# Modulated mixed-layer network with convolution, attention and a linear recurrence

A Trainium2 kernel in raw Bass, and a series of changes to it. Each change is traced through the code, then its result is given.

The host code builds `plan`, a list of weight-slab stages, norms and special steps, and every engine but Pool walks that same list, some of it in hardware loops made by `sweep`. Sync loads weight slabs into the two halves of `raw`, the Scalar and Vector engines split them into `w_hi` and `w_lo`, and the Tensor engine multiplies them into PSUM bank pairs that the Scalar and Vector engines evacuate. Beside this, Pool takes modulation weights in 256-column blocks (Sync loads the first eight) and multiplies them into `modprod`; the Scalar engine's `sum_products` reduces each product into `modcol`, from which norms and gates take their columns. Ordering between engines is by semaphores, many of whose thresholds are running totals such as `s.g0`, `s.e0` and `s.m0`, computed once over the whole plan.

## The inputs

The reference program's inputs, by name, type and shape:

~~~text
x: float32 [1, 256, 1024]
c: float32 [1, 1024]
ctx: float32 [1, 256, 1024]
c_ctx: float32 [1024]
w_ada: float32 [2, 1024, 6144]
b_ada: float32 [2, 6144]
norm1_g: float32 [2, 1024]
w_in: float32 [2, 1024, 4608]
conv_dw: float32 [2, 31, 512]
conv_dw_b: float32 [2, 512]
conv_ln_g: float32 [2, 512]
conv_ln_b: float32 [2, 512]
w_conv_out: float32 [2, 512, 1024]
na_rpb: float32 [2, 8, 15, 31]
w_na_out: float32 [2, 512, 1024]
w_out: float32 [2, 1024, 1024]
norm2_g: float32 [2, 1024]
w_up: float32 [2, 1024, 5632]
ffn_dw: float32 [2, 3, 5632]
ffn_dw_b: float32 [2, 5632]
w_down: float32 [2, 2816, 1024]
final_norm_g: float32 [1024]
c_2: float32 [1, 1024]
mod_w_2: float32 [2, 1024, 9216]
mod_b_2: float32 [2, 9216]
norm_g_2: float32 [2, 3, 1024]
ffn_w_gu_2: float32 [2, 2, 1024, 5632]
ffn_w_down_2: float32 [2, 2, 2816, 1024]
sb_w_qkv_2: float32 [1, 1024, 3072]
sb_w_o_2: float32 [1, 1024, 1024]
lru_w_in_2: float32 [1, 1024, 2560]
lru_conv_w_2: float32 [1, 4, 1280]
lru_conv_b_2: float32 [1, 1280]
lru_w_r_2: float32 [1, 10, 128, 128]
lru_b_r_2: float32 [1, 1280]
lru_w_i_2: float32 [1, 10, 128, 128]
lru_b_i_2: float32 [1, 1280]
lru_lambda_2: float32 [1, 1280]
lru_w_out_2: float32 [1, 1280, 1024]
final_norm_g_2: float32 [1024]
~~~

## The kernel

This version passes the check below. Parts that the changes do not touch are left out, as marked.

~~~python
from contextlib import ExitStack
from dataclasses import dataclass
import numpy as np
import concourse.bass as bass
from concourse import mybir
P = 128
D = 1024
T = 256
DC = D // P
GRID_W = 64
CONV_C, CONV_K = 4, 31
PAD = CONV_K // 2
UW = T + 2 * PAD + 2
HD = 64
NA_H, NA_C = 8, 4
SB_H = 16
FC = 22
FA = 12
RC = 10
SLAB = 16 * P
CONV_PIECES = 11
LN_AT = 6
HALF = SLAB // 2
EPS = 1e-6
N_MOD_A, N_MOD_B = 6 * D // 256, 9 * D // 256
N_MOD = 2 * N_MOD_A + 2 * N_MOD_B
N_FIRST = 8
N_DOUBLE = N_MOD_A + 8
SERIES = 10
F32 = mybir.dt.float32
F32R = mybir.dt.float32r
ALU = mybir.AluOpType
ACT = mybir.ActivationFunctionType
RADD = bass.bass_isa.ReduceOp.add
AXX = mybir.AxisListType.X
# ... lines 36 to 48 left out
PCOL, NPARAM = param_columns()
TCOL = {"ident": (0, 128), "ones": (128, 128), "ntri": (256, 128), "nones": (384, 128), "cos": (512, 256),
        "sin": (768, 256)}
NTAB = 1024
NMASK = 768
# ... lines 54 to 69 left out
def build(nc, a):
    plan = []
    def stage(kind, src, width, bodies, **kw):
        src = src if isinstance(src, tuple) else (src, src)
        width = width if isinstance(width, tuple) else (width, width)
        plan.append(("slabs", Stage(kind, src, width, bodies, **kw)))
    def norm(x, kind, l, v, need, dest="h"):
        plan.append(("norm", dict(x=x, kind=kind, l=l, v=v, need=need, dest=dest)))
    def layer_a(l, x):
        dbl = l == 0 and x == "ctx"
        norm(x, "a", l, 0, l * N_MOD_A + 8)
        stage("glu", a[f"w_glu{l}"], SLAB, 2, mods=1)
        rope = x == "x"
        qk = "qr" if rope else "q"
        stage(qk, a[f"w_q{l}"], SLAB, 1, mods=1, arg=dict(dst="q", rope=rope, scale=HD ** -0.5, conv=(l, 0, 2)))
        stage(qk, a[f"w_k{l}"], SLAB, 1, mods=1, arg=dict(dst="k" if rope else "kc", rope=rope, scale=1.0, conv=(l, 2, 4)))
        stage("v", a[f"w_v{l}"], SLAB, 1, mods=1, arg=dict(dst="v" if rope else "vc", conv=(l, 4, 6), heads=NA_H))
        stage("gate", a[f"w_gate{l}"], SLAB, 4, mods=1, arg=dict(l=l, ctx=x == "ctx"))
        stage("merge", a[f"w_merge{l}"], SLAB, 2, mods=1)
        stage("out", a[f"w_out{l}"], SLAB, 2, mods=1 + l,
              arg=dict(x=x, kind="a", l=l, v=2, need=l * N_MOD_A + 12))
        norm(x, "a", l, 3, l * N_MOD_A + 20)
        stage("upa", a[f"w_up{l}"], SLAB, FC // 2, mods=1, arg=dict(l=l))
        for part in range(2):
            stage("down", a[f"w_down{l}{part}"], (FA, FC - FA)[part] * P, 4, kc=(FA, FC - FA)[part], mods=0 if dbl else 1,
                  arg=dict(x=x, kind="a", l=l, v=5, need=(l + 1) * N_MOD_A, part=part))
    def ffn_b(l, f, sub, mods):
        base = 2 * N_MOD_A + l * N_MOD_B + 12 * sub
        norm("x", "b", l, 3 * sub, base + 8)
        stage("upb", a[f"w_gu{l}{f}"], SLAB, FC // 2, mods=mods[0])
        for part in range(2):
            stage("down", a[f"w_dn{l}{f}{part}"], (FA, FC - FA)[part] * P, 4, kc=(FA, FC - FA)[part], mods=mods[1 + part],
                  arg=dict(x="x", kind="b", l=l, v=3 * sub + 2, need=base + 12, part=part, half=True))
    layer_a(0, "ctx")
    layer_a(0, "x")
    norm("ctx", "a", 1, 0, N_MOD_A + 8)
    stage("q", a["w_k1"], SLAB, 1, mods=1, arg=dict(dst="kc", rope=False, scale=1.0, conv=None))
    stage("v", a["w_v1"], SLAB, 1, mods=2, arg=dict(dst="vc", conv=None, heads=NA_H))
    layer_a(1, "x")
    norm("x", "fa", 0, 0, 0, dest="x")
    ffn_b(0, 0, 0, (1, 1, 1))
    norm("x", "b", 0, 3, 2 * N_MOD_A + 20)
    stage("q", a["w_sbq"], SLAB, 2, arg=dict(dst="sbq", rope=False, scale=HD ** -0.5, conv=None))
    stage("q", a["w_sbk"], SLAB, 2, arg=dict(dst="sbk", rope=False, scale=1.0, conv=None))
    stage("v", a["w_sbv"], SLAB, 2, arg=dict(dst="sbv", conv=None, heads=SB_H))
    plan.append(("stick", {}))
    stage("out", a["w_sbo"], SLAB, 2, arg=dict(x="x", kind="b", l=0, v=5, need=2 * N_MOD_A + 24))
    ffn_b(0, 1, 2, (0, 0, 0))
    ffn_b(1, 0, 0, (0, 0, 0))
    norm("x", "b", 1, 3, 2 * N_MOD_A + N_MOD_B + 20)
    stage("lin", a["w_lin"], SLAB, RC // 2)
    stage("lgate", a["w_lg"], 2 * P, RC // 2, kc=1)
    plan.append(("lru", {}))
    stage("down", a["w_lout"], RC * P, 4, kc=RC,
          arg=dict(x="x", kind="b", l=1, v=5, need=2 * N_MOD_A + N_MOD_B + 24, part=2))
    ffn_b(1, 1, 2, (0, 0, 0))
    norm("x", "fb", 0, 0, 0, dest="y")
    g = xn = 0
    m = N_FIRST
    n_out, last_entry, n_attn = 0, None, 0
    of_kind, seen, before, n_h, n_bias, had_x = {}, {}, None, 0, 0, False
    for what, s in plan:
        if what == "slabs":
            s.g0, s.m0, s.e0, s.x0 = g, m, of_kind.get(s.kind, 0), xn
            n = 2 * s.bodies
            g += n
            m += s.mods * s.bodies
            of_kind[s.kind] = s.e0 + n
            if s.kind == "gate":
                s.arg.update(i=n_attn, n_bias=n_bias, had=dict(of_kind))
                n_attn += 1
                n_bias += not s.arg["ctx"]
            if s.kind == "out":
                xn += 2 * n
            if s.kind == "down":
                xn += n
            if before is not None:
                before.nxt = s
            before = s
        else:
            s["i"] = seen.get(what, 0)
            seen[what] = s["i"] + 1
            s["x0"] = xn
            s["had"] = dict(of_kind)
            if what == "norm":
                s["ih"], s["outs"] = n_h, n_out
                n_out += s["dest"] != "h"
                what1, s1 = last_entry if last_entry else ("", None)
                s["fused"] = what1 == "slabs" and s1.kind in ("out", "down") and s1.arg["x"] == s["x"] and s1.kind
                if s["fused"]:
                    s1.norm_i = s["i"]
                n_h += s["dest"] == "h"
                s["first_x"] = s["x"] == "x" and not had_x
                had_x = had_x or s["x"] == "x"
        if what == "slabs" and last_entry and last_entry[0] == "norm":
            s.after = last_entry[1]
        last_entry = (what, s)
    n_mod = m
    assert n_mod <= N_MOD
    first = next(s for what, s in plan if what == "slabs")
    with ExitStack() as ctx:
        def sb(name, shape, dt=F32):
            return ctx.enter_context(nc.sbuf_tensor(name, shape, dt))
        def sem(name):
            return ctx.enter_context(nc.semaphore(name))
        raw = sb("raw", [P, 2, SLAB])
        w_hi = sb("w_hi", [P, 2, SLAB], F32R)
        w_lo = sb("w_lo", [P, 2, SLAB], F32R)
        res = {"x": sb("x_res", [P, DC, T]), "ctx": sb("ctx_res", [P, DC, T])}
        h_hi = sb("h_hi", [P, DC, T], F32R)
        h_lo = sb("h_lo", [P, DC, T], F32R)
        e_at = -(-nc.sbuf_base // 32) * 32
        e_both = sb("e_both", [P, 2, FC, T], F32R)
# ... lines 183 to 185 left out
        modprod = sb("modprod", [P, 2, D])
        cact = sb("cact", [P, 2, D])
        modcol = sb("modcol", [P, 2, 2 * N_MOD])
        par = sb("par", [P, NPARAM])
# ... lines 190 to 227 left out
        pb = [ctx.enter_context(nc.psum_tensor(f"bank_pair{k}", [P, 2, 512], F32)) for k in range(2)]
        ps_t = ctx.enter_context(nc.psum_tensor("ps_t", [P, 2, 512], F32))
        ps_o = ctx.enter_context(nc.psum_tensor("ps_o", [P, 2, 512], F32))
        def pcol(name, k=0, n=1):
            at = PCOL[name][0] + k
            return par[:, at:at + n]
# ... lines 234 to 274 left out
        def sweep(eng, s, body):
            n = s.bodies
            if n <= 3 or s.kind == "lgate":
                for b in range(n):
                    body(b, b == 0, b == n - 1)
            else:
                body(0, True, False)
                with eng.Fori(1, n - 1) as b:
                    body(b, False, False)
                body(n - 1, False, True)
# ... lines 285 to 297 left out
        def wait_up(eng, s, value):
            if not isinstance(value, int) or value > 0:
                eng.wait_ge(s, value)
        @block.sync
        def _(sp):
            sp.dma_start(cact[:, 1, :], a["vectors"][:, D:2 * D]).then_inc(vec_in[1], 16)
            for k in range(6):
                sp.dma_start(mod_first[k], a["w_mod"][k].rearrange("p (c k) -> p c k", c=2)).then_inc(first_in[k], 16)
                if k == 0:
                    sp.dma_start(cact[:, 0, :], a["vectors"][:, 0:D]).then_inc(vec_in[0], 16)
                if k == 1:
                    sp.dma_start(res["ctx"][:], a["ctx"]).then_inc(setup_in[2], 16)
                if k == 3:
                    sp.dma_start(tab[:], a["tables"]).then_inc(setup_in[1], 16)
                    sp.dma_start(par[:], a["params"]).then_inc(setup_in[0], 16)
            def load(s, b, p):
                g = s.g0 + 2 * b + p
                wait_up(sp, lo_ready, 2 * g - 2)
                j = 2 * b + p
                sp.dma_start(raw[:, p, 0:s.width[p]], s.src[p][j]).then_inc(raw_in[p], 16)
            for k in (6, 7):
                sp.wait_ge(mod_mul, 2 * (k - 5))
                sp.wait_ge(mod_ctx_done, 2 * (k - 5))
                sp.dma_start(mod_first[k - 6], a["w_mod"][k].rearrange("p (c k) -> p c k", c=2))\
                  .then_inc(first_in[k], 16)
            load(first, 0, 0)
            load(first, 0, 1)
            for what, s in plan:
                if what == "norm" and s["kind"] == "fa":
                    sp.wait_ge(att_max, NA_H * n_attn)
                    sp.dma_start(masks, a["masks"]).then_inc(masks_in, 16)
                if what != "slabs":
                    continue
                def body(b, is_first, last, s=s):
                    for p in range(2):
                        if not (s is first and is_first):
                            load(s, b, p)
                sweep(sp, s, body)
            for f in range(2):
                sp.wait_ge(norm_out, DC + 4 * (f + 1))
                sp.dma_start(a["y"][:, 4 * f:4 * f + 4, :], nsq[:, 4 * f:4 * f + 4, :]).then_inc(stored, 16)
            sp.wait_ge(stored, 32)
        @block.gpsimd
        def _(pool):
            def multiply(m, c, tile, vec):
                wait_up(pool, mod_done, 2 * m + c - 1)
                nc.gpsimd.tensor_tensor(modprod[:, c, :], tile[:, c, :], cact[:, vec, :], ALU.mult).then_inc(mod_mul, 1)
            def load_mod(m, c, double):
                pool.wait_ge(mod_mul, 2 * m - 1 + c)
                if double:
                    pool.wait_ge(mod_ctx_done, 2 * m - 1 + c)
                nc.gpsimd.dma_start(modraw[:, c, :], a["w_mod"][m, :, D * c:D * (c + 1)]).then_inc(mod_in[c], 16)
            pool.wait_ge(c_ready, 2)
            for m in range(N_FIRST):
                pool.wait_ge(first_in[m], 16)
                for c in range(2):
                    multiply(m, c, mod_first[m % 6], 0)
            for c in range(2):
                load_mod(N_FIRST, c, True)
            def steps(m0, m1, vec, double):
                if m1 > m0:
                    with pool.Fori(m0, m1) as m:
                        for c in range(2):
                            pool.wait_ge(mod_in[c], 16 * (m - N_FIRST + 1))
                            multiply(m, c, modraw, vec)
                            load_mod(m + 1, c, double)
            top = n_mod - 1
            steps(N_FIRST, min(N_DOUBLE, top), 0, True)
            if top > N_DOUBLE:
                pool.wait_ge(mod_ctx_done, 2 * N_DOUBLE)
                nc.gpsimd.dma_start(res["x"][:], a["x"]).then_inc(setup_in[3], 16)
                nc.gpsimd.dma_start(cact[:, 1, :], a["vectors"][:, 2 * D:3 * D]).then_inc(vec_in[2], 16)
            steps(N_DOUBLE, min(2 * N_MOD_A, top), 0, False)
            if top > 2 * N_MOD_A:
                pool.wait_ge(c_ready, 4)
                steps(2 * N_MOD_A, top, 1, False)
            for c in range(2):
                pool.wait_ge(mod_in[c], 16 * (top - N_FIRST + 1))
                multiply(top, c, modraw, 1 if top >= 2 * N_MOD_A else 0)
        @block.scalar
        def _(act):
            chain = [0]
            def link(ins):
                chain[0] += 1
                ins.then_inc(act_chain, 1)
                act.wait_ge(act_chain, chain[0])
            def split_hi(nx, f):
                if nx is None:
                    return
                s, b, p = nx
                g, w = s.g0 + 2 * b + p, s.width[p] // 2
                if f == 0:
                    act.wait_ge(raw_in[p], 16 * (s.g0 // 2) + 16 + 16 * b)
                wait_up(act, half_done, 2 * g - 3 + f)
                nc.scalar.activation(w_hi[:, p, HALF * f:HALF * f + w], raw[:, p, w * f:w * (f + 1)], ACT.Copy)\
                    .then_inc(hi_ready, 1)
            def sum_products(m):
                for c in range(2):
                    act.wait_ge(mod_mul, 2 * m + c + 1)
                    nc.scalar.activation(modprod[:, c, :], modprod[:, c, :], ACT.Copy,
                                         accum_out=modcol[:, 0, bass.ds(2 * m + c, 1)]).then_inc(mod_done, 1)
            def mods(s, b):
                if s is first and b == 0:
                    for m in range(4, N_FIRST):
                        sum_products(m)
                for q in range(s.mods):
                    sum_products(s.m0 + s.mods * b + q)
            for v in (1, 0):
                act.wait_ge(vec_in[v], 16)
                nc.scalar.activation(cact[:, v, :], cact[:, v, :], ACT.Silu).then_inc(c_ready, 1)
            act.wait_ge(setup_in[0], 16)
            lam = pcol("lru_lam", 0, RC)
            link(nc.scalar.activation(small[:, 0, :], lam, ACT.Abs))
            nc.scalar.activation(small[:, 1, :], small[:, 0, :], ACT.Exp, scale=-1.0).then_inc(c_ready, 1)
            for m in range(4):
                sum_products(m)
            for g, f in ((0, 0), (0, 1), (1, 0)):
                split_hi((first, 0, g), f)
            def do_norm(n):
                i, x = n["i"], res[n["x"]]
                if i == 0:
                    act.wait_ge(setup_in[2], 16)
                if n["first_x"]:
                    act.wait_ge(setup_in[3], 16)
                    act.wait_ge(vec_in[2], 16)
                    nc.scalar.activation(cact[:, 1, :], cact[:, 1, :], ACT.Silu).then_inc(c_ready, 1)
                if not n["fused"]:
                    wait_up(act, updated, n["x0"])
                    wait_up(act, hn_lo, DC * n["ih"])
                    wait_up(act, norm_out, DC * n["outs"])
                    for k in range(DC):
                        nc.scalar.activation(nsq[:, k, :], x[:, k, :], ACT.Square).then_inc(sq_ready, 1)
                act.preload_act_table_set("sqrt_and_others")
                act.wait_ge(ms_ready, i + 1)
                nc.scalar.activation(nrm[:, 1, :], nrm[:, 0, :], ACT.Sqrt).then_inc(std_ready, 1)
                if n["dest"] == "h":
                    for k in range(DC):
                        act.wait_ge(norm_ready, DC * n["ih"] + k + 1)
                        nc.scalar.activation(h_hi[:, k, :], nsq[:, k, :], ACT.Identity, bias=cols[:, 1, k:k + 1])\
                            .then_inc(hn_hi, 1)
            def do_glu(s):
                def body(b, is_first, last):
                    for p in range(2):
                        g, e = s.g0 + 2 * b + p, s.e0 + 2 * b + p
                        prepare(split_hi, s, b, p, last)
                        act.wait_ge(half_done, 2 * g + 2)
                        wait_up(act, glu_mul, e - 1)
                        nc.scalar.activation(scr[:, p, 0, :], pb[p][:, 1, 0:T], ACT.Sigmoid).then_inc(glu_sig, 1)
                    mods(s, b)
                sweep(act, s, body)
            def do_q(s):
                r = s.arg
                def body(b, is_first, last):
                    for p in range(2):
                        g, e = s.g0 + 2 * b + p, s.e0 + 2 * b + p
                        j = 2 * (2 * b + p)
                        prepare(split_hi, s, b, p, last)
                        act.wait_ge(half_done, 2 * g + 2)
                        if r["rope"]:
                            wait_up(act, q_roped, e - 1)
                            o = scr[:, p, :, :]
                        else:
                            o = dst[r["dst"]][:, j:j + 2, :]
                        nc.scalar.activation(o, pb[p][:, :, 0:T], ACT.Copy, scale=r["scale"])\
                            .then_inc(r_copied if r["rope"] else q_copied, 1)
                    mods(s, b)
                sweep(act, s, body)
            def do_v(s):
                def body(b, is_first, last):
                    for p in range(2):
                        g = s.g0 + 2 * b + p
                        j = 256 * (2 * b + p)
                        prepare(split_hi, s, b, p, last)
                        act.wait_ge(half_done, 2 * g + 2)
                        nc.scalar.activation(dst[s.arg["dst"]][:, :, j:j + 256], pb[p][:, :, 0:T], ACT.Copy)\
                            .then_inc(v_copied, 1)
                    mods(s, b)
                sweep(act, s, body)
            def load_bias(l, hd):
                nc.scalar.dma_start(bias[:, hd % 2, :, :], a["rel_bias"][l, hd]).then_inc(bias_in[hd % 2], 16)
            def do_gate(s):
                n = s.arg
                i, l, is_ctx = n["i"], n["l"], n["ctx"]
                a0, keys = NA_H * i, 256 if is_ctx else 512
                if not is_ctx:
                    wait_up(act, att_max, a0)
                    load_bias(l, 0)
                    load_bias(l, 1)
                for h in range(NA_H + 2):
                    if h < NA_H:
                        act.wait_ge(att_max, a0 + h + 1)
                        if not is_ctx and h + 2 < NA_H:
                            load_bias(l, h + 2)
                        for t in range(2):
# ... lines 492 to 501 left out
                        nc.scalar.activation(
                            att_pt[:, k % 2, 0:nk, :].rearrange("p k (t q) -> p t k q", t=2),
                            ps_t[:, :, 0:keys].rearrange("p t (k q) -> p t k q", q=P), ACT.Copy).then_inc(att_tc, 1)
                        act.wait_ge(half_done, 2 * (s.g0 + j) + 2)
                        nc.scalar.activation(gates[:, :, j, :], pb[j % 2][:, 0, :].rearrange("p (c t) -> p c t", c=2),
                                             ACT.Copy).then_inc(gate_copied, 1)
                    if h >= 2:
                        k = h - 2
                        r = HD * (k % 2)
                        act.wait_ge(att_o, a0 + k + 1)
                        nc.scalar.activation(e_hi[r:r + HD, CONV_C + k // 2, :], ps_o[r:r + HD, k % 2, 0:T],
                                             ACT.Copy).then_inc(att_hi, 1)
                    if h >= 2 and h % 2 == 0:
                        mods(s, h // 2 - 1)
                    if h == LN_AT:
                        for k in range(2):
                            act.wait_ge(ln_centred, 2 * i + k + 1)
                            nc.scalar.activation(ln_y[:, 2 * k:2 * k + 2, :], cy[:, 2 * k:2 * k + 2, :], ACT.Square)\
                                .then_inc(ln_sq, 1)
                    if h == LN_AT + 1:
                        act.wait_ge(ln_ms, i + 1)
                        nc.scalar.activation(ln_r[:, 1, :], ln_r[:, 0, :], ACT.Sqrt).then_inc(ln_std, 1)
                for k in range(CONV_C):
                    act.wait_ge(ln_scaled, CONV_C * i + k + 1)
                    link(nc.scalar.activation(ln_y[:, k, :], cy[:, k, :], ACT.Silu, bias=pcol(f"ln_b{l}", k),
                                              scale=pcol(f"ln_g{l}", k)))
                    nc.scalar.activation(e_hi[:, k, :], ln_y[:, k, :], ACT.Copy).then_inc(ln_hi, 1)
                for f in range(4):
                    nc.scalar.activation(gates[:, :, 2 * f:2 * f + 2, :], gates[:, :, 2 * f:2 * f + 2, :],
                                         ACT.Sigmoid).then_inc(gm_sig, 1)
            def do_merge(s):
                def body(b, is_first, last):
                    for p in range(2):
                        prepare(split_hi, s, b, p, last)
                        for f in range(2):
                            k = 2 * (2 * b + p) + f
                            act.wait_ge(gm_sum, 2 * s.e0 + k + 1)
                            nc.scalar.activation(e_hi[:, 8 + k, :], scr2[:, 0, f, :], ACT.Copy).then_inc(gm_hi, 1)
                    mods(s, b)
                sweep(act, s, body)
            def do_residual(s):
                x = res[s.arg["x"]]
                n = 2 if s.kind == "out" else 1
                def body(b, is_first, last):
                    for p in range(2):
                        prepare(split_hi, s, b, p, last)
                        if s.norm_i is not None:
                            for q in range(n):
                                k = n * (2 * b + p) + q
                                act.wait_ge(updated, s.x0 + k + 1)
                                nc.scalar.activation(nsq[:, k, :], x[:, k, :], ACT.Square).then_inc(sq_ready, 1)
                    mods(s, b)
                sweep(act, s, body)
            def do_upa(s):
                l = s.arg["l"]
                taps, fb = pview(f"ffn_w{l}", 3), pview(f"ffn_b{l}", 1)
                def step(b, p, last, has_tail):
                    j = 2 * b + p
                    g, e = s.g0 + j, s.e0 + j
                    prepare(split_hi, s, b, p, last)
                    if has_tail:
                        act.wait_ge(up_tap, 4 * e)
                        nc.scalar.activation(scr[:, 1 - p, 1, :], scr[:, 1 - p, 1, :], ACT.Silu).then_inc(up_silu, 1)
                    act.wait_ge(half_done, 2 * g + 2)
                    wait_up(act, up_lo, e - 1)
# ... lines 567 to 570 left out
                    if has_tail:
                        act.wait_ge(up_mul, e)
                        nc.scalar.activation(e_hi[:, j - 1, :], scr[:, 1 - p, 0, :], ACT.Copy).then_inc(up_hi, 1)
                def body(b, is_first, last):
                    step(b, 0, last, not is_first)
                    step(b, 1, last, True)
                    mods(s, b)
                sweep(act, s, body)
                e = s.e0 + FC
                act.wait_ge(up_tap, 4 * e)
                nc.scalar.activation(scr[:, 1, 1, :], scr[:, 1, 1, :], ACT.Silu).then_inc(up_silu, 1)
                act.wait_ge(up_mul, e)
                nc.scalar.activation(e_hi[:, FC - 1, :], scr[:, 1, 0, :], ACT.Copy).then_inc(up_hi, 1)
            def do_upb(s):
                def step(b, p, last, has_tail):
# ... lines 586 to 588 left out
                    if has_tail:
                        act.wait_ge(upb_mul, e)
                        nc.scalar.activation(e_hi[:, j - 1, :], scr[:, 1 - p, 1, :], ACT.Copy).then_inc(upb_hi, 1)
                    act.wait_ge(half_done, 2 * g + 2)
                    nc.scalar.activation(scr[:, p, 0, :], pb[p][:, 0, 0:T], ACT.Silu).then_inc(upb_silu, 1)
                def body(b, is_first, last):
                    step(b, 0, last, not is_first)
                    step(b, 1, last, True)
                    mods(s, b)
                sweep(act, s, body)
                act.wait_ge(upb_mul, s.e0 + FC)
                nc.scalar.activation(e_hi[:, FC - 1, :], scr[:, 1, 1, :], ACT.Copy).then_inc(upb_hi, 1)
            def do_stick(n):
                act.preload_act_table_set("natural_log_exp_and_others")
# ... lines 603 to 635 left out
                def body(b, is_first, last):
                    step(b, 0, last, not is_first)
                    step(b, 1, last, True)
# ... lines 639 to 642 left out
                def body(b, is_first, last):
                    for p in range(2):
                        j = 2 * b + p
                        prepare(split_hi, s, b, p, last)
                        act.wait_ge(half_done, 2 * (s.g0 + j) + 2)
                        nc.scalar.activation(l_r[:, j, :], pb[p][:, 0, 0:T], ACT.Sigmoid, bias=pcol("lru_br", j))
                        nc.scalar.activation(l_i[:, j, :], pb[p][:, 1, 0:T], ACT.Sigmoid, bias=pcol("lru_bi", j))\
                            .then_inc(lru_gates, 1)
# ... lines 651 to 668 left out
        def _(dve):
            chain = [0]
            def link(ins):
                chain[0] += 1
                ins.then_inc(dve_chain, 1)
                dve.wait_ge(dve_chain, chain[0])
# ... lines 675 to 692 left out
            def mods(s, b):
                for q in range(s.mods):
                    if s.m0 + q < N_DOUBLE:
                        m = s.m0 + s.mods * b + q
                        mod_ctx(m, modraw, 16 * (m - N_FIRST + 1))
            def pad_edges():
                link(nc.vector.memset(u_pad[:, :, 0:PAD], 0.0))
                link(nc.vector.memset(u_pad[:, :, PAD + T:UW], 0.0))
            dve.wait_ge(c_ready, 1)
            for m in range(N_FIRST):
                dve.wait_ge(first_in[m], 16)
                mod_ctx(m, mod_first[m % 6], None)
            dve.wait_ge(c_ready, 3)
            e_, u_, v_, p_ = small[:, 1, :], small[:, 2, :], small[:, 3, :], small[:, 0, :]
            link(nc.vector.tensor_scalar(v_, e_, 2.0, None, ALU.add))
# ... lines 708 to 736 left out
            def do_norm(n):
                i, x, kind, l, v = n["i"], res[n["x"]], n["kind"], n["l"], n["v"]
                if kind in ("a", "b"):
                    mod_vector(n, v, 1, 0.0)
                    mod_vector(n, v + 1, 0, 1.0)
                    gain = {("a", 0): pcol(f"norm1{l}", 0, 8), ("a", 3): pcol(f"norm2{l}", 0, 8)}[(kind, v)] \
                        if kind == "a" else pcol(f"norm_b{l}", 8 * (v // 3), 8)
                    link(nc.vector.tensor_tensor(cols[:, 0, :], cols[:, 0, :], gain, ALU.mult))
                dve.wait_ge(sum_ready, i + 1)
                wait_up(dve, updated, n["x0"])
                nc.vector.tensor_scalar(nrm[:, 0, :], ps_t[:, 0, 0:T], 1.0 / D, EPS, ALU.mult, ALU.add)\
                    .then_inc(ms_ready, 1)
                dve.wait_ge(std_ready, i + 1)
                newton_rsqrt(nrm[:, 0, :], nrm[:, 1, :], nrm[:, 2, :], nrm[:, 3, :])
                if n["dest"] != "h":
                    for k in range(DC):
                        o = x[:, k, :] if n["dest"] == "x" else nsq[:, k, :]
                        nc.vector.scalar_tensor_tensor(out=o, in0=x[:, k, :], scalar=pcol(f"final_{kind[1]}", k),
                                                       in1=nrm[:, 3, :], op0=ALU.mult, op1=ALU.mult)\
                            .then_inc(norm_out, 1)
                    return
                for k in range(DC + 2):
                    if k < DC:
                        nc.vector.scalar_tensor_tensor(out=nsq[:, k, :], in0=x[:, k, :], scalar=cols[:, 0, k:k + 1],
                                                       in1=nrm[:, 3, :], op0=ALU.mult, op1=ALU.mult)\
                            .then_inc(norm_ready, 1)
                    if k >= 2:
                        q = k - 2
                        dve.wait_ge(hn_hi, DC * n["ih"] + q + 1)
                        nc.vector.scalar_tensor_tensor(out=h_lo[:, q, :], in0=nsq[:, q, :], scalar=cols[:, 1, q:q + 1],
                                                       in1=h_hi[:, q, :].bitcast(F32), op0=ALU.add,
                                                       op1=ALU.subtract).then_inc(hn_lo, 1)
            def do_glu(s):
                pad_edges()
                def body(b, is_first, last):
                    for p in range(2):
                        j = 2 * b + p
                        prepare(split_lo, s, b, p, last)
                        dve.wait_ge(glu_sig, s.e0 + j + 1)
                        nc.vector.tensor_tensor(u_pad[:, j, PAD:PAD + T], pb[p][:, 0, 0:T], scr[:, p, 0, :], ALU.mult)\
                            .then_inc(glu_mul, 1)
                    mods(s, b)
# ... lines 779 to 798 left out
            def do_q(s):
                r = s.arg
                def body(b, is_first, last):
                    for p in range(2):
                        j = 2 * (2 * b + p)
                        prepare(split_lo, s, b, p, last)
                        if r["rope"]:
                            dve.wait_ge(r_copied, s.e0 + 2 * b + p + 1)
                            q_in, q_sw, o = scr[:, p, :, :], scr2[:, p, :, :], dst[r["dst"]][:, j:j + 2, :]
                            both = lambda name: table(name).unsqueeze(1).broadcast_to([P, 2, T])
                            link(nc.vector.stream_shuffle(q_sw, q_in, [(k + 16) % 32 for k in range(32)]))
                            link(nc.vector.tensor_tensor(o, q_in, both("cos"), ALU.mult))
                            link(nc.vector.tensor_tensor(q_sw, q_sw, both("sin"), ALU.mult))
                            nc.vector.tensor_tensor(o, o, q_sw, ALU.add).then_inc(q_roped, 1)
                        if r["conv"]:
                            conv_piece((r["conv"][0], r["conv"][1] + p, 0), conv_i[0])
                    mods(s, b)
                sweep(dve, s, body)
            def do_v(s):
                def body(b, is_first, last):
                    for p in range(2):
                        prepare(split_lo, s, b, p, last)
                        if s.arg["conv"]:
                            conv_piece((s.arg["conv"][0], s.arg["conv"][1] + p, 0), conv_i[0])
                    mods(s, b)
                sweep(dve, s, body)
                if s.arg["conv"]:
                    conv_i[0] += 1
            def do_gate(s):
# ... lines 828 to 830 left out
                for h in range(NA_H + 2):
# ... lines 832 to 877 left out
                    if h == LN_AT + 2:
# ... lines 879 to 881 left out
                        for k in range(CONV_C):
                            nc.vector.tensor_tensor(cy[:, k, :], cy[:, k, :], ln_r[:, 3, :], ALU.mult)\
                                .then_inc(ln_scaled, 1)
                    if h % 2 == 0 and h >= 2:
                        mods(s, h // 2 - 1)
                for k in range(CONV_C):
                    dve.wait_ge(ln_hi, CONV_C * i + k + 1)
                    nc.vector.tensor_tensor(e_lo[:, k, :], ln_y[:, k, :], e_hi[:, k, :].bitcast(F32), ALU.subtract)\
                        .then_inc(ln_lo, 1)
            def do_merge(s):
                def body(b, is_first, last):
                    for p in range(2):
                        j = 2 * b + p
                        g = s.g0 + j
                        prepare(split_lo, s, b, p, last)
                        for f in range(2):
                            k = 2 * j + f
                            dve.wait_ge(half_done, 2 * g + f + 1)
                            dve.wait_ge(gm_sig, s.e0 + j + 1)
                            wait_up(dve, gm_hi, 2 * s.e0 + k - 1)
                            nc.vector.tensor_tensor(scr[:, f, :, :], pb[p][:, f, :].rearrange("p (c t) -> p c t", c=2),
                                                    gates[:, :, k, :], ALU.mult).then_inc(gm_mul, 1)
                            dve.wait_ge(gm_mul, 2 * s.e0 + k + 1)
                            nc.vector.tensor_tensor(scr2[:, 0, f, :], scr[:, f, 0, :], scr[:, f, 1, :], ALU.add)\
                                .then_inc(gm_sum, 1)
                        for f in range(2):
                            k = 2 * j + f
                            dve.wait_ge(gm_hi, 2 * s.e0 + k + 1)
                            nc.vector.tensor_tensor(e_lo[:, 8 + k, :], scr2[:, 0, f, :], e_hi[:, 8 + k, :].bitcast(F32),
                                                    ALU.subtract).then_inc(gm_lo, 1)
                    mods(s, b)
                sweep(dve, s, body)
            def gate_columns(r, x0):
                half = r.get("half")
                wait_up(dve, updated, x0)
                mod_vector(r, r["v"], 2, 0.0 if r["kind"] == "a" else 1.0)
                if half:
                    link(nc.vector.tensor_scalar(cols[:, 2, :], cols[:, 2, :], 0.5, None, ALU.mult))
            def do_out(s):
                r = s.arg
                x = res[r["x"]]
                gate_columns(r, s.x0)
                def body(b, is_first, last):
                    for p in range(2):
                        g = s.g0 + 2 * b + p
                        prepare(split_lo, s, b, p, last)
                        dve.wait_ge(half_done, 2 * g + 2)
                        for q in range(2):
                            k = 2 * (2 * b + p) + q
                            nc.vector.scalar_tensor_tensor(out=x[:, k, :], in0=pb[p][:, q, 0:T],
                                                           scalar=cols[:, 2, k:k + 1], in1=x[:, k, :],
                                                           op0=ALU.mult, op1=ALU.add).then_inc(updated, 1)
                    mods(s, b)
                sweep(dve, s, body)
            def do_down(s):
# ... lines 937 to 941 left out
                def body(b, is_first, last):
                    for p in range(2):
                        j = 2 * b + p
                        prepare(split_lo, s, b, p, last)
                        dve.wait_ge(half_done, 2 * (s.g0 + j) + 2)
                        if r["part"] == 1:
                            dve.wait_ge(updated, s.x0 - 8 + j + 1)
                        nc.vector.scalar_tensor_tensor(out=x[:, j, :], in0=pb[p][:, 0, 0:T], scalar=gate[:, j, :],
                                                       in1=x[:, j, :], op0=ALU.mult, op1=ALU.add)\
                            .then_inc(updated, 1)
                    mods(s, b)
                sweep(dve, s, body)
# ... lines 954 to 980 left out
                def body(b, is_first, last):
                    step(b, 0, last, not is_first)
                    step(b, 1, last, True)
                    mods(s, b)
# ... lines 985 to 1001 left out
                def body(b, is_first, last):
                    step(b, 0, last, not is_first)
                    step(b, 1, last, True)
                    mods(s, b)
                sweep(dve, s, body)
                tail_lo(s.e0 + FC, 1, FC - 1)
            def do_stick(n):
                dve.wait_ge(masks_in, 16)
                for h in range(SB_H + 2):
                    if 1 <= h <= SB_H:
                        k = h - 1
                        dve.wait_ge(st_r, k + 1)
                        nc.vector.tensor_tensor(sb_z[:, k % 2, 1, :], pb[1][:, k % 2, 0:384], sb_z[:, k % 2, 1, :],
                                                ALU.add).then_inc(st_v, 1)
                    if h < SB_H:
                        z, w, zm = pb[0][:, h % 2, 0:384], sb_z[:, h % 2, 0, :], sb_z[:, h % 2, 1, :]
                        dve.wait_ge(st_ln, h + 1)
                        wait_up(dve, st_w, h - 1)
                        nc.vector.tensor_tensor(zm, z, masks[:, 384:768], ALU.add).then_inc(st_sp, 1)
                        nc.vector.scalar_tensor_tensor(out=w, in0=z, scalar=0.0, in1=w, op0=ALU.max, op1=ALU.add)\
                            .then_inc(st_sp, 1)
# ... lines 1023 to 1031 left out
            def do_lin(s):
# ... lines 1033 to 1037 left out
                def step(b, p, last, has_tail):
# ... lines 1039 to 1041 left out
                    for k in range(1, 4):
                        if k > 1:
                            dve.wait_ge(lin_tap, 3 * j + k - 1)
                        nc.vector.scalar_tensor_tensor(out=l_x[:, j, k:T], in0=pb[p][:, 1, 0:T - k],
                                                       scalar=w[:, j, 3 - k:4 - k], in1=l_x[:, j, k:T],
                                                       op0=ALU.mult, op1=ALU.add).then_inc(lin_tap, 1)
                    if has_tail:
                        tail_lo(j - 1)
                def body(b, is_first, last):
                    step(b, 0, last, not is_first)
                    step(b, 1, last, True)
                    mods(s, b)
# ... lines 1054 to 1056 left out
                def body(b, is_first, last):
                    for p in range(2):
                        prepare(split_lo, s, b, p, last)
# ... lines 1060 to 1082 left out
        def _(pe):
# ... lines 1084 to 1089 left out
            def sum_squares(i, k, start, stop):
                pe.wait_ge(sq_ready, DC * i + k + 1)
                return nc.tensor.matmul(ps_t[:, 0, 0:T], ones, nsq[:, k, :], start=start, stop=stop)
            def freed(s, b, p):
# ... lines 1094 to 1146 left out
            def half(s, b, p, f, is_first):
# ... lines 1148 to 1155 left out
                else:
                    xs = chunks(s, b, p, f)
                    n, one = len(xs), s.kind == "down"
                    for k, x in enumerate(xs):
                        if s.after is not None and is_first and p == 0 and f == 0:
                            pe.wait_ge(hn_lo, DC * s.after["ih"] + k + 1)
                        c = HALF * f + P * k
                        if s.kind == "merge":
# ... lines 1164 to 1172 left out
                def body(b, is_first, last):
                    for p in range(2):
                        operands_ready(s, b, p, is_first)
                        free_banks(s, b, p, is_first)
                        for f in range(2):
                            half(s, b, p, f, is_first)
                        if s.norm_i is not None and not (is_first and p == 0):
                            n = 2 if s.kind == "out" else 1
                            for q in range(n):
                                sum_squares(s.norm_i, n * (2 * b + p - 1) + q, is_first and p == 1 and q == 0, False)
                sweep(pe, s, body)
            def do_norm(n):
                left = DC if not n["fused"] else (2 if n["fused"] == "out" else 1)
                for k in range(DC - left, DC):
                    ins = sum_squares(n["i"], k, k == 0, k == DC - 1)
                ins.then_inc(sum_ready, 1)
# ... lines 1189 to 1292 left out
def _pack_rows(w):
    return np.ascontiguousarray(w.T.reshape(-1, 2, P, w.shape[0]).transpose(0, 2, 1, 3).reshape(-1, P, 2 * w.shape[0]))
def _pairs(n, off):
    return [c for j in range(n) for c in (j, off + j)]
def _rows(v):
    return v.reshape(-1, P).T
def _taps(w):
    return w.T.reshape(-1, P, w.shape[0]).transpose(1, 0, 2).reshape(P, -1)
# ... lines 1301 to 1393 left out
def kernel(**inputs):
# ... lines 1395 to 1398 left out
    aps = {k: nc.dram_tensor(f"in_{k}", v.shape, F32, kind="ExternalInput").ap() for k, v in host.items()}
    aps["y"] = nc.dram_tensor("y", (P, DC, T), F32, kind="ExternalOutput").ap()
# ... lines 1401 to 1405 left out
~~~

## The check

Each version is built for the chip and then run in the instruction-level simulator with its race detector on. The run must end, and the outputs must be finite and agree with the reference within bounds. A version can fail by a data race (a PSUM bank conflict among them), a semaphore race, a deadlock, NaN or inf, wrong values, a read of memory that it has not written, or a refusal by the build. The simulator fills memory that was never written with NaN and refuses most reads of bytes that still belong to an earlier tile.

## Change 1, to the kernel above

This one passes the check and is taken as given; a later change starts from it.

~~~diff
--- before.py
+++ after.py
@@ -124,6 +124,8 @@
           arg=dict(x="x", kind="b", l=1, v=5, need=2 * N_MOD_A + N_MOD_B + 24, part=2))
     ffn_b(1, 1, 2, (0, 0, 0))
     norm("x", "fb", 0, 0, 0, dest="y")
+    if a.get("cut"):
+        plan = plan[:a["cut"]]
     g = xn = 0
     m = N_FIRST
     n_out, last_entry, n_attn = 0, None, 0
@@ -165,6 +167,9 @@
             s.after = last_entry[1]
         last_entry = (what, s)
     n_mod = m
+    print("n_mod", n_mod)
+    if "debug" in a:
+        a["debug"].extend(plan)
     assert n_mod <= N_MOD
     first = next(s for what, s in plan if what == "slabs")
     with ExitStack() as ctx:
@@ -333,10 +338,15 @@
                         if not (s is first and is_first):
                             load(s, b, p)
                 sweep(sp, s, body)
-            for f in range(2):
-                sp.wait_ge(norm_out, DC + 4 * (f + 1))
-                sp.dma_start(a["y"][:, 4 * f:4 * f + 4, :], nsq[:, 4 * f:4 * f + 4, :]).then_inc(stored, 16)
-            sp.wait_ge(stored, 32)
+            if any(what == "norm" and s["dest"] == "y" for what, s in plan):
+                for f in range(2):
+                    sp.wait_ge(norm_out, DC + 4 * (f + 1))
+                    sp.dma_start(a["y"][:, 4 * f:4 * f + 4, :], nsq[:, 4 * f:4 * f + 4, :]).then_inc(stored, 16)
+                sp.wait_ge(stored, 32)
+            else:
+                sp.wait_ge(updated, xn)
+                sp.dma_start(a["y"], res[a["cut_out"]][:]).then_inc(stored, 16)
+                sp.wait_ge(stored, 16)
         @block.gpsimd
         def _(pool):
             def multiply(m, c, tile, vec):
~~~

## Change 2, on top of change 1

~~~diff
--- before.py
+++ after.py
@@ -107,7 +107,7 @@
     stage("v", a["w_v1"], SLAB, 1, mods=2, arg=dict(dst="vc", conv=None, heads=NA_H))
     layer_a(1, "x")
     norm("x", "fa", 0, 0, 0, dest="x")
-    ffn_b(0, 0, 0, (1, 1, 1))
+    ffn_b(0, 0, 0, (1, 1, 0))
     norm("x", "b", 0, 3, 2 * N_MOD_A + 20)
     stage("q", a["w_sbq"], SLAB, 2, arg=dict(dst="sbq", rope=False, scale=HD ** -0.5, conv=None))
     stage("q", a["w_sbk"], SLAB, 2, arg=dict(dst="sbk", rope=False, scale=1.0, conv=None))
@@ -124,8 +124,6 @@
           arg=dict(x="x", kind="b", l=1, v=5, need=2 * N_MOD_A + N_MOD_B + 24, part=2))
     ffn_b(1, 1, 2, (0, 0, 0))
     norm("x", "fb", 0, 0, 0, dest="y")
-    if a.get("cut"):
-        plan = plan[:a["cut"]]
     g = xn = 0
     m = N_FIRST
     n_out, last_entry, n_attn = 0, None, 0
~~~

The change gives the second `down` part of `ffn_b(0, 0, 0, ...)` zero modulation blocks per body instead of one, and removes the `cut` truncation. Two things are to be checked: whether `n_mod` still covers the largest `need` that any later norm or gate asks for, and whether Pool's `steps` and its final `multiply` on `top` match the blocks that `sum_products` consumes on the Scalar engine.

`m` starts at `N_FIRST`, 8, and each slab stage adds `s.mods * s.bodies`. `layer_a(0, "ctx")` adds 24, `layer_a(0, "x")` 32, the two layer-1 context stages 1 and 2, and `layer_a(1, "x")` 34, which makes 101. The edited `ffn_b` adds 11 for `upb`, 4 for its first `down` and 0 for its second. Later stages add none: the version it starts from already stood at 120, the limit of `assert n_mod <= N_MOD`. So `n_mod` is 116. The last `ffn_b(1, 1, 2, (0, 0, 0))` has `base` 108; its norm needs 116 blocks, but its `down` carries `need=base + 12`, 120.

On Pool, `top` is 115, so the loop over the first 8 blocks, `steps` and the last `multiply` together make 232 products. `sum_products` consumes exactly those, so `mod_done` ends at 232.

The gate's vector, `v` 8, consists of blocks 116 to 119, and 120 blocks are 240 increments. The Vector engine waits for 8 that no engine will make. `updated` stays short and the final norm never raises `norm_out`; Sync halts before its wait on that, in `load`, on a `lo_ready` that the Vector engine no longer raises.

Verdict: it deadlocks.

Result: the version deadlocked.

~~~text
DeadlockException: Deadlock detected!
simulate(): machine quiescent with 42 timeline(s) still parked — deadlock:
  core 0 I-11941: parked on SemWait { wait: SyncWait { sync_type: semaphore, id: 120, ant_name: Some("mod_done"), wait_mode: sem_ge_imm, wait_value: Some(240), wait_reg: None }, receive_overhead_ns: 7 }
  core 0 I-11943: parked on DeviceAcquire { device: Engine { engine: DVE, component: WAIT_STAGE }, role: OTHER, parts: DeviceParts { mask: 65535, mode: 0 } }
  core 0 I-11945: parked on DeviceAcquire { device: Engine { engine: DVE, component: WAIT_STAGE }, role: OTHER, parts: DeviceParts { mask: 65535, mode: 0 } }
  core 0 I-24407: parked on DeviceAcquire { device: Engine { engine: PE, component: WAIT_STAGE }, role: OTHER, parts: DeviceParts { mask: 65535, mode: 0 } }
[cut]
~~~

## Change 3, to the kernel above

~~~diff
--- before.py
+++ after.py
@@ -899,10 +899,10 @@
                             dve.wait_ge(half_done, 2 * g + f + 1)
                             dve.wait_ge(gm_sig, s.e0 + j + 1)
                             wait_up(dve, gm_hi, 2 * s.e0 + k - 1)
-                            nc.vector.tensor_tensor(scr[:, f, :, :], pb[p][:, f, :].rearrange("p (c t) -> p c t", c=2),
+                            nc.vector.tensor_tensor(scr2[:, 1, :, :], pb[p][:, f, :].rearrange("p (c t) -> p c t", c=2),
                                                     gates[:, :, k, :], ALU.mult).then_inc(gm_mul, 1)
                             dve.wait_ge(gm_mul, 2 * s.e0 + k + 1)
-                            nc.vector.tensor_tensor(scr2[:, 0, f, :], scr[:, f, 0, :], scr[:, f, 1, :], ALU.add)\
+                            nc.vector.tensor_tensor(scr2[:, 0, f, :], scr2[:, 1, 0, :], scr2[:, 1, 1, :], ALU.add)\
                                 .then_inc(gm_sum, 1)
                         for f in range(2):
                             k = 2 * j + f
~~~

The change makes `do_merge` write both halves' gated products to `scr2[:, 1]` instead of to `scr[:, f]`, and sum them from there. Two things are to be checked: whether the multiply for one `f` is ordered after the add that reads the previous products from `scr2[:, 1]`, and whether no other access to `scr2[:, 1]` from an earlier stage can still be pending when merge writes it.

In `do_merge` the add for one `k` reads `scr2[:, 1, 0, :]` and `scr2[:, 1, 1, :]` and then raises `gm_sum`. The next multiply writes all of `scr2[:, 1, :, :]`. Before it stand `half_done`, which counts the Tensor engine's slab halves, `gm_sig`, raised by sigmoids in the earlier gate stage, and `wait_up(dve, gm_hi, 2 * s.e0 + k - 1)`. In the first merge `s.e0` is 0, so at `k` 1 that value is 0 and `wait_up` issues no wait. The `gm_mul` wait orders a multiply before its own add, not an add before the next multiply.

Nothing therefore orders the add of `k` 0 before the multiply of `k` 1. Both sit on the Vector queue, but the Trainium skill's page "VectorE: DVE Perf Modes" calls the gap between two ops no data fence and lets an op that is not held start earlier. The second write races with the first read.

As for earlier stages, the printed lines of `do_q` touch `scr2` only under `r["rope"]`, which is false in the opening `layer_a(0, "ctx")`. The conflict arises inside merge itself.

Verdict: it fails with a data race.

Result: the version failed with a data race.

~~~text
RaceCondition: Single-core race (core 0)
WRITE(arena) without proper synchronization with prior op READ(arena) which is DVE instruction #343, but this WRITE is only synchronized with DVE instructions through #342.
Prior Instruction I-6839 : DVE TensorTensor wait:S[gm_mul]>=1 out=[dt.float32@arena_set+8320:[[11392, 128], [1, 256]]] in=[dt.float32@arena_set+8832:[[11392, 128], [1, 256]], dt.float32@arena_set+9088:[[11392, 128], [1, 256]]] op=AluOpType.add  update:S[gm_sum]++1
Current Instruction I-6842 : DVE TensorTensor wait:S[gm_sig]>=1 out=[dt.float32@arena_set+8832:[[11392, 128], [1, 512]]] in=[dt.float32@bank_pair0_set+512:[[1024, 128], [1, 512]], dt.float32@e_plain_49_set+2304:[[11264, 128], [5632, 2], [1, 256]]] op=AluOpType.mult  update:S[gm_mul]++1
~~~

## Change 4, to the kernel above

~~~diff
--- before.py
+++ after.py
@@ -460,7 +460,6 @@
                             o = dst[r["dst"]][:, j:j + 2, :]
                         nc.scalar.activation(o, pb[p][:, :, 0:T], ACT.Copy, scale=r["scale"])\
                             .then_inc(r_copied if r["rope"] else q_copied, 1)
-                    mods(s, b)
                 sweep(act, s, body)
             def do_v(s):
                 def body(b, is_first, last):
@@ -471,7 +470,6 @@
                         act.wait_ge(half_done, 2 * g + 2)
                         nc.scalar.activation(dst[s.arg["dst"]][:, :, j:j + 256], pb[p][:, :, 0:T], ACT.Copy)\
                             .then_inc(v_copied, 1)
-                    mods(s, b)
                 sweep(act, s, body)
             def load_bias(l, hd):
                 nc.scalar.dma_start(bias[:, hd % 2, :, :], a["rel_bias"][l, hd]).then_inc(bias_in[hd % 2], 16)
@@ -511,8 +509,6 @@
                         act.wait_ge(att_o, a0 + k + 1)
                         nc.scalar.activation(e_hi[r:r + HD, CONV_C + k // 2, :], ps_o[r:r + HD, k % 2, 0:T],
                                              ACT.Copy).then_inc(att_hi, 1)
-                    if h >= 2 and h % 2 == 0:
-                        mods(s, h // 2 - 1)
                     if h == LN_AT:
                         for k in range(2):
                             act.wait_ge(ln_centred, 2 * i + k + 1)
@@ -537,7 +533,6 @@
                             k = 2 * (2 * b + p) + f
                             act.wait_ge(gm_sum, 2 * s.e0 + k + 1)
                             nc.scalar.activation(e_hi[:, 8 + k, :], scr2[:, 0, f, :], ACT.Copy).then_inc(gm_hi, 1)
-                    mods(s, b)
                 sweep(act, s, body)
             def do_residual(s):
                 x = res[s.arg["x"]]
~~~

The change removes the Scalar engine's `mods(s, b)` calls from `do_q`, `do_v`, `do_gate` and `do_merge`, while the plan's `mods` counts stay the same. Two things are to be checked: whether `mod_done` still reaches every value that Pool's `multiply` waits for, and whether every `modcol` column that a norm or gate reads is still written by a `sum_products` call.

On the Scalar engine `mod_done` rises by two per `sum_products`. The setup sums blocks 0 to 3, and `do_glu` sums 4 to 7, then 8 and 9, which makes 20. The first context layer assigns block 10 to q, 11 to k, 12 to v, 13 to 16 to gate and 17 to 18 to merge. The next surviving `mods` call is in the `out` stage, at block 19.

Pool's `multiply(11, 0)` waits for `mod_done` 2 * 11 - 1 = 21, so Pool halts at 20 with block 11 loaded and `load_mod(12, 0)` not issued. The Vector engine still calls `mods` in `do_v`, where `mod_ctx` for block 12 is given the threshold 16 * 5 = 80 on `mod_in[0]`; only four loads, 64, have been issued. The Scalar engine cannot leave `do_gate`, because its wait on `ln_scaled` needs the Vector engine's `do_gate`, which follows `do_v`. Vector waits for Pool, Pool for Scalar, Scalar for Vector.

At the second place, columns 20 to 37 of `modcol[:, 0]` lose their writer, and the `out` gate of `layer_a(0, "x")` needs blocks 8 to 11. That fault lies behind `do_v`, so the circle is met first.

Verdict: it deadlocks.

Result: the version deadlocked.

~~~text
DeadlockException: Deadlock detected!
simulate(): machine quiescent with 23 timeline(s) still parked — deadlock:
  Core 0: DVE waits for PL, PL waits for ACT, ACT waits for DVE.
  The program has branches, so an instruction said to be still to come may never run.
  Core 0: DVE is stuck at I-6386 (EventSemaphore, just before kernel.py:684): mod_in0 (Sem117)
~~~

## Change 5, to the kernel above

~~~diff
--- before.py
+++ after.py
@@ -409,8 +409,6 @@
             lam = pcol("lru_lam", 0, RC)
             link(nc.scalar.activation(small[:, 0, :], lam, ACT.Abs))
             nc.scalar.activation(small[:, 1, :], small[:, 0, :], ACT.Exp, scale=-1.0).then_inc(c_ready, 1)
-            for m in range(4):
-                sum_products(m)
             for g, f in ((0, 0), (0, 1), (1, 0)):
                 split_hi((first, 0, g), f)
             def do_norm(n):
@@ -419,14 +417,15 @@
                     act.wait_ge(setup_in[2], 16)
                 if n["first_x"]:
                     act.wait_ge(setup_in[3], 16)
-                    act.wait_ge(vec_in[2], 16)
-                    nc.scalar.activation(cact[:, 1, :], cact[:, 1, :], ACT.Silu).then_inc(c_ready, 1)
                 if not n["fused"]:
                     wait_up(act, updated, n["x0"])
                     wait_up(act, hn_lo, DC * n["ih"])
                     wait_up(act, norm_out, DC * n["outs"])
                     for k in range(DC):
                         nc.scalar.activation(nsq[:, k, :], x[:, k, :], ACT.Square).then_inc(sq_ready, 1)
+                if n["x"] == "x" and n["kind"] == "a" and (n["l"], n["v"]) == (0, 3):
+                    act.wait_ge(vec_in[2], 16)
+                    nc.scalar.activation(cact[:, 1, :], cact[:, 1, :], ACT.Silu).then_inc(c_ready, 1)
                 act.preload_act_table_set("sqrt_and_others")
                 act.wait_ge(ms_ready, i + 1)
                 nc.scalar.activation(nrm[:, 1, :], nrm[:, 0, :], ACT.Sqrt).then_inc(std_ready, 1)
@@ -443,7 +442,6 @@
                         act.wait_ge(half_done, 2 * g + 2)
                         wait_up(act, glu_mul, e - 1)
                         nc.scalar.activation(scr[:, p, 0, :], pb[p][:, 1, 0:T], ACT.Sigmoid).then_inc(glu_sig, 1)
-                    mods(s, b)
                 sweep(act, s, body)
             def do_q(s):
                 r = s.arg
~~~

The change removes the Scalar engine's first four `sum_products` calls and `do_glu`'s `mods(s, b)`, and moves the second `Silu` on `cact[:, 1, :]` to a later norm. Two things are to be checked: whether `mod_done` still reaches the values that Pool's `multiply` waits for from the first blocks on, and whether `c_ready` reaches 4 before any engine's progress to that norm depends on it.

Pool's `multiply(m, c, ...)` waits for `mod_done` 2 * m + c - 1 through `wait_up`. For block 0 the values are -1 and 0, so both halves run and `mod_mul` becomes 2. Block 1 needs `mod_done` 1. With the setup loop gone, the Scalar engine goes straight from the `Exp` to `split_hi((first, 0, g), f)`, whose first call waits for `raw_in[0]` 16.

That load is issued by Sync in `load(first, 0, 0)`, behind the loop `for k in (6, 7)`. At `k` 7 the loop waits for `mod_mul` 4, and Pool stands at 2. So Scalar waits for Sync, Sync for Pool, and Pool for a `sum_products` that can only follow on the Scalar engine's own queue, in later stages. No norm completes, and blocks 4 to 9 have also lost their caller in `do_glu`.

The moved `Silu` closes no circle of its own. Pool asks for `c_ready` 4 only before block `2 * N_MOD_A`, 48, and the plan assigns blocks up to 44 before that norm. The engines halt long before it.

Verdict: it deadlocks.

Result: the version deadlocked.

~~~text
DeadlockException: Deadlock detected!
simulate(): machine quiescent with 51 timeline(s) still parked — deadlock:
  core 0 I-12149: parked on DeviceAcquire { device: Engine { engine: PE, component: WAIT_STAGE }, role: OTHER, parts: DeviceParts { mask: 65535, mode: 0 } }
  core 0 I-12149: parked on SemWait { wait: SyncWait { sync_type: semaphore, id: 130, ant_name: Some("sq_ready"), wait_mode: sem_ge_imm, wait_value: Some(1), wait_reg: None }, receive_overhead_ns: 29 }
  core 0 I-12151: parked on DeviceAcquire { device: Engine { engine: PE, component: WAIT_STAGE }, role: OTHER, parts: DeviceParts { mask: 65535, mode: 0 } }
  core 0 I-12153: parked on DeviceAcquire { device: Engine { engine: PE, component: WAIT_STAGE }, role: OTHER, parts: DeviceParts { mask: 65535, mode: 0 } }
[cut]
~~~
